# Ordered and throttled weight loads, paired sums of squares, a fixed order for the pool mixer's vector work, and a reworked final norm

A Trainium2 kernel in Tile, reviewed for correctness before it was run.

## The reference

~~~python
import jax, jax.numpy as jnp
from jax import lax
import numpy as np
D_MODEL = 2048
BATCH = 1
SEQ = 256
DEPTH = 2
DEC_BATCH = 8
DEC_SEQ = 4
PAST_LEN = 2048
PAGE_SIZE = 128
N_META = 16
D_A = D_MODEL // 2
D_B = D_MODEL // 2
K_A = 31
K_B = 3
D_IN_EVEN = 2 * D_A + 3 * D_B
POOL_WINDOWS = (2, 4, 8, 16)
N_POOL_GROUPS = 4
D_POOL = D_MODEL // N_POOL_GROUPS
POOL_BUF = 15
D_FF = 4 * D_MODEL
N_EVEN = (DEPTH + 1) // 2
N_ODD = DEPTH // 2
EPS = 1e-6
kernel_name = "hybrid_conv_pool_decoder_step"
def rmsnorm(x, g):
    xf = x.astype(jnp.float32)
    y = xf * lax.rsqrt(jnp.mean(xf * xf, axis=-1, keepdims=True) + EPS)
    return (y * g.astype(jnp.float32)).astype(x.dtype)
def layernorm(x, g, b):
    xf = x.astype(jnp.float32)
    mu = jnp.mean(xf, axis=-1, keepdims=True)
    xc = xf - mu
    y = xc * lax.rsqrt(jnp.mean(xc * xc, axis=-1, keepdims=True) + EPS)
    return (y * g.astype(jnp.float32) + b.astype(jnp.float32)).astype(x.dtype)
def causal_dwconv(x_ext, w):
    c = x_ext.shape[-1]
    return lax.conv_general_dilated(
        x_ext, w[:, None, :].astype(x_ext.dtype), window_strides=(1,), padding='VALID',
        dimension_numbers=('NWC', 'WIO', 'NWC'), feature_group_count=c)
def even_mixer(h, buf_a, buf_b, w_in, conv_a_w, conv_a_b, ln_g, ln_b, conv_b_w, w_out):
    proj = jnp.einsum('nld,de->nle', h, w_in)
    a_val, a_gate, b_gate, c_gate, b_x = jnp.split(
        proj, [D_A, 2 * D_A, 2 * D_A + D_B, 2 * D_A + 2 * D_B], axis=-1)
    a = a_val * jax.nn.sigmoid(a_gate)
    a_ext = jnp.concatenate([buf_a, a], axis=1)
    a_conv = causal_dwconv(a_ext, conv_a_w) + conv_a_b.astype(a.dtype)
    a_out = jax.nn.silu(layernorm(a_conv, ln_g, ln_b))
    v = c_gate * b_x
    v_ext = jnp.concatenate([buf_b, v], axis=1)
    b_out = b_gate * causal_dwconv(v_ext, conv_b_w)
    y = jnp.einsum('nle,ed->nld', jnp.concatenate([a_out, b_out], axis=-1), w_out)
    return y, a_ext[:, -(K_A - 1):], v_ext[:, -(K_B - 1):]
def pool_mixer(h, buf, pos, w_groups, scale):
    l = h.shape[1]
    u_ext = jnp.concatenate([buf, h], axis=1)
    cs = jnp.cumsum(u_ext.astype(jnp.float32), axis=1)
    cs = jnp.pad(cs, ((0, 0), (1, 0), (0, 0)))
    end = cs[:, POOL_BUF + 1:]
    hf = h.astype(jnp.float32)
    outs = []
    for g, w in enumerate(POOL_WINDOWS):
        sl = slice(g * D_POOL, (g + 1) * D_POOL)
        start = cs[:, POOL_BUF + 1 - w:POOL_BUF + 1 - w + l, sl]
        cnt = jnp.minimum(pos + 1, w).astype(jnp.float32)[None, :, None]
        pooled = (end[..., sl] - start) / cnt - hf[..., sl]
        outs.append(jnp.einsum('nlc,cd->nld', pooled, w_groups[g].astype(jnp.float32)))
    y = jnp.concatenate(outs, axis=-1) * scale.astype(jnp.float32)
    return y.astype(h.dtype), u_ext[:, -POOL_BUF:]
def squared_relu_mlp(h, w_up, w_down):
    return jnp.einsum('nlf,fd->nld', jnp.square(jax.nn.relu(jnp.einsum('nld,df->nlf', h, w_up))), w_down)
def trunk(x, pos, bufs_a, bufs_b, bufs_p, norm_mix, norm_mlp, norm_final, w_in_even,
          conv_a_w, conv_a_b, ln_a_g, ln_a_b, conv_b_w, w_out_even, pool_w, pool_scale,
          w_mlp_up, w_mlp_down):
    new_a, new_b, new_p = [], [], []
    for layer in range(DEPTH):
        h = rmsnorm(x, norm_mix[layer])
        if layer % 2 == 0:
            e = layer // 2
            y, na, nb = even_mixer(h, bufs_a[e], bufs_b[e], w_in_even[e], conv_a_w[e], conv_a_b[e],
                                   ln_a_g[e], ln_a_b[e], conv_b_w[e], w_out_even[e])
            new_a.append(na)
            new_b.append(nb)
        else:
            o = layer // 2
            y, npool = pool_mixer(h, bufs_p[o], pos, pool_w[o], pool_scale[o])
            new_p.append(npool)
        x = x + y
        x = x + squared_relu_mlp(rmsnorm(x, norm_mlp[layer]), w_mlp_up[layer], w_mlp_down[layer])
    x = rmsnorm(x, norm_final)
    return x, jnp.stack(new_a), jnp.stack(new_b), jnp.stack(new_p)
def setup_inputs(seed: int = 0) -> dict:
    key = jax.random.key(seed)
    ks = jax.random.split(key, 20)
    def nrm(k, shape, scale):
        return jax.random.normal(k, shape, jnp.float32) * scale
    return {
        "x_prompt": nrm(ks[0], (BATCH, SEQ, D_MODEL), 1.0),
        "x_sample": nrm(ks[1], (DEC_BATCH, DEC_SEQ, D_MODEL), 1.0),
        "state_conv_a": nrm(ks[2], (N_EVEN, DEC_BATCH, K_A - 1, D_A), 0.5),
        "state_conv_b": nrm(ks[3], (N_EVEN, DEC_BATCH, K_B - 1, D_B), 0.5),
        "state_pool": nrm(ks[4], (N_ODD, DEC_BATCH, POOL_BUF, D_MODEL), 1.0),
        "meta_tokens": nrm(ks[5], (N_META, D_MODEL), 1.0),
        "norm_mix": 1.0 + nrm(ks[6], (DEPTH, D_MODEL), 0.02),
        "norm_mlp": 1.0 + nrm(ks[7], (DEPTH, D_MODEL), 0.02),
        "norm_final": 1.0 + nrm(ks[8], (D_MODEL,), 0.02),
        "w_in_even": nrm(ks[9], (N_EVEN, D_MODEL, D_IN_EVEN), D_MODEL ** -0.5),
        "conv_a_w": nrm(ks[10], (N_EVEN, K_A, D_A), K_A ** -0.5),
        "conv_a_b": nrm(ks[11], (N_EVEN, D_A), 0.02),
        "ln_a_g": 1.0 + nrm(ks[12], (N_EVEN, D_A), 0.02),
        "ln_a_b": nrm(ks[13], (N_EVEN, D_A), 0.02),
        "conv_b_w": nrm(ks[14], (N_EVEN, K_B, D_B), K_B ** -0.5),
        "w_out_even": nrm(ks[15], (N_EVEN, D_A + D_B, D_MODEL), (D_A + D_B) ** -0.5),
        "pool_w": nrm(ks[16], (N_ODD, N_POOL_GROUPS, D_POOL, D_POOL), D_POOL ** -0.5),
        "pool_scale": 1.0 + nrm(ks[17], (N_ODD, D_MODEL), 0.02),
        "w_mlp_up": nrm(ks[18], (DEPTH, D_MODEL, D_FF), D_MODEL ** -0.5),
        "w_mlp_down": nrm(ks[19], (DEPTH, D_FF, D_MODEL), D_FF ** -0.5),
    }
def reference(x_prompt, x_sample, state_conv_a, state_conv_b, state_pool, meta_tokens,
              norm_mix, norm_mlp, norm_final, w_in_even, conv_a_w, conv_a_b, ln_a_g, ln_a_b,
              conv_b_w, w_out_even, pool_w, pool_scale, w_mlp_up, w_mlp_down):
    params = (norm_mix, norm_mlp, norm_final, w_in_even, conv_a_w, conv_a_b, ln_a_g, ln_a_b,
              conv_b_w, w_out_even, pool_w, pool_scale, w_mlp_up, w_mlp_down)
    dt = x_prompt.dtype
    meta = jnp.broadcast_to(meta_tokens.astype(dt)[None], (BATCH, N_META, D_MODEL))
    xp = jnp.concatenate([meta, x_prompt], axis=1)
    pos_p = jnp.arange(N_META + SEQ, dtype=jnp.int32)
    zeros_a = [jnp.zeros((BATCH, K_A - 1, D_A), dt) for _ in range(N_EVEN)]
    zeros_b = [jnp.zeros((BATCH, K_B - 1, D_B), dt) for _ in range(N_EVEN)]
    zeros_p = [jnp.zeros((BATCH, POOL_BUF, D_MODEL), dt) for _ in range(N_ODD)]
    yp, new_conv_a_prompt, new_conv_b_prompt, new_pool_prompt = trunk(
        xp, pos_p, zeros_a, zeros_b, zeros_p, *params)
    y_prompt = yp[:, N_META:]
    pos_s = PAST_LEN + jnp.arange(DEC_SEQ, dtype=jnp.int32)
    bufs_a = [state_conv_a[e] for e in range(N_EVEN)]
    bufs_b = [state_conv_b[e] for e in range(N_EVEN)]
    bufs_p = [state_pool[o] for o in range(N_ODD)]
    y_sample, new_conv_a_sample, new_conv_b_sample, new_pool_sample = trunk(
        x_sample, pos_s, bufs_a, bufs_b, bufs_p, *params)
    return (y_prompt, y_sample, new_conv_a_prompt, new_conv_b_prompt, new_pool_prompt,
            new_conv_a_sample, new_conv_b_sample, new_pool_sample)
_drawn_inputs = setup_inputs
def setup_inputs(seed=0):
    import zlib
    import numpy as np
    out = dict(_drawn_inputs(seed))
    spreads = {}
    factors = {'norm_mlp': 2.711,
     'norm_final': 2.865,
     'conv_a_b': 3.691,
     'ln_a_g': 6.508,
     'ln_a_b': 7.031,
     'pool_scale': 6.081}
    for name, (base, spread) in spreads.items():
        noise = np.random.default_rng([zlib.crc32(name.encode()), seed]).standard_normal(out[name].shape)
        drawn = base * np.exp(spread * noise) if base else spread * noise
        out[name] = __import__('jax').numpy.asarray(drawn.astype(out[name].dtype))
    for name, factor in factors.items():
        out[name] = (out[name] * factor).astype(out[name].dtype)
    return out
~~~

## The kernel before

This version passed the check below.

~~~python
from contextlib import ExitStack
import numpy as np
import concourse.bacc as bacc
import concourse.bass as bass
import concourse.tile as tile
from concourse import mybir
from concourse.bass_utils import run_bass_kernel_spmd
from concourse.masks import make_identity
F32 = mybir.dt.float32
F32R = mybir.dt.float32r
AF = mybir.ActivationFunctionType
ALU = mybir.AluOpType
P = 128
D = 2048
NK = D // P
DFF = 4 * D
NMETA, SEQ, NB, NS = 16, 256, 8, 4
TP = NMETA + SEQ
T = TP + NB * NS
TE = T + NB * NS
T1 = T - NMETA
KA, KB = 31, 3
EA = KA - 1 + NS
EB = KB - 1 + NS
XA = KA - 1 + TP
XB = KB - 1 + TP
NI = 8
PB = 15
EP = PB + NS
NBLK = 4
CT, HT, WB = 16, 8, 5
WARM = 9
ST_AT, NI_AT = 24, (52, 60)
LN_AT = (56, 84, 92)
NM_AT = ((60, 66), (96, 104))
NP_AT = (12, 16)
EPS = 1e-6
def grouped(ks, ms, first):
    ks, ms = list(ks), list(ms)
    order = [(k, m) for k in ks for m in ms[:first]]
    return order + [(k, m) for m in ms[first:] for k in ks]
def in_proj_columns():
    a = [[i, NI + i] for i in range(NI)]
    b = [[2 * NI + i, 3 * NI + i, 4 * NI + i] for i in range(NI)]
    order = a[0] + a[1]
    for i in range(NI):
        order += (a[i + 2] if i + 2 < NI else []) + b[i]
    return order
IN_ORDER = grouped(range(NK), in_proj_columns(), 4)
OUT_B_ORDER = grouped(range(NI, NK), range(NK), 6)
OUT_A_ORDER = grouped(range(NI), range(NK), 6)
OUT_ORDER = OUT_B_ORDER + OUT_A_ORDER
GROUPS = (3, 2, 1, 0)
POOL_ORDER = [
    (g, k, m) for g in GROUPS for k, m in grouped(range(4), range(4), 4 if g == GROUPS[0] else 0)
]
CHANNELS = [tuple(range(NK)), [4 * g + k for g in GROUPS for k in range(4)]]
def up_order(layer, j):
    return grouped(CHANNELS[layer], range(j * CT, (j + 1) * CT), UP_FIRST[layer] if j == 0 else 0)
def down_order(layer, j):
    return grouped(range(j * CT, (j + 1) * CT), CHANNELS[1 - layer], 4)
UP_FIRST = (4, 7)
UP_ORDER, DOWN_ORDER = (
    [[x for j in range(NBLK) for x in order(layer, j)] for layer in range(2)]
    for order in (up_order, down_order)
)
C_NMIX, C_NMLP, C_NFIN = 0, 2 * NK, 4 * NK
C_CAB = 5 * NK
C_LNG, C_LNB = C_CAB + NI, C_CAB + 2 * NI
C_PSC = C_LNB + NI
C_CBW = C_PSC + NK
C_CAW = C_CBW + NI * KB
NPAR = C_CAW + NI * KA
def view(ap, dims, offset=0):
    return bass.AP(ap.tensor, ap.offset + offset, [list(ap.ap[0])] + dims)
def trunk(
    tc, xT, par, sa, sb, sp, w_in, w_out, w_pool, w_up, w_down, o_y, o_cap, o_cas, o_cbp, o_cbs,
    o_pold, o_pnew,
):
    nc = tc.nc
    act, dve, pe = nc.scalar, nc.vector, nc.tensor
    ctx = ExitStack()
    const = ctx.enter_context(tc.tile_pool(name="const", bufs=1))
    wpool = ctx.enter_context(tc.tile_pool(name="wpool", bufs=2))
    tmp = ctx.enter_context(tc.tile_pool(name="tmp", bufs=2))
    psum = ctx.enter_context(tc.tile_pool(name="psum", bufs=8, space=bass.MemoryType.PSUM))
    def bank(name):
        return psum.tile([P, 512], F32, tag="mm", name=name)
    pt = const.tile([P, NPAR], F32, name="pt")
    x = const.tile([P, NK, T], F32, name="x")
    ident = const.tile([P, P], F32, name="ident")
    ones = const.tile([P, P], F32, name="ones")
    inv_d = const.tile([P, 1], F32, name="inv_d")
    inv_a = const.tile([P, P], F32, name="inv_a")
    r = [const.tile([P, T], F32, name=f"r{i}") for i in range(2)]
    def halves(pool, name, n):
        return [
            tuple(pool.tile([P, n], F32R, name=f"{name}{p}{k}", bufs=1) for p in "hl")
            for k in range(8)
        ]
    S0, S1, S2 = halves(const, "s0", T), halves(const, "s1", TE), halves(const, "s2", T)
    X0 = S0 + S1
    YC = S0 + S2
    U = S0 + S2
    def pcol(c):
        return pt[:, c : c + 1]
    def split(hi, lo, v, pin=None):
        a = act.copy(hi, v)
        b = dve.tensor_tensor(out=lo, in0=v, in1=hi.bitcast(F32), op=ALU.subtract)
        if pin:
            pin(a)
            pin(b)
    chunks = []
    for w, n in ((w_in, len(IN_ORDER)), (w_out, len(OUT_ORDER))):
        chunks += [w[c] for c in range(n // CT)]
    for layer in range(2):
        if layer:
            chunks += [w_pool[c] for c in range(4)]
        for j in range(NBLK):
            for w in (w_up, w_down):
                chunks += [w[layer][c] for c in range(j * NK, (j + 1) * NK)]
    loaded, ready = [], {}
    LOADS = 4
    def load(upto, parts=(CT,)):
        while len(loaded) < min(upto, len(chunks)):
            c = len(loaded)
            wt = wpool.tile([P, CT * P], F32, tag="wt", name=f"wt{c}", bufs=3)
            loaded.append(wt)
            at = 0
            for n in parts:
                s = slice(at * P, (at + n) * P)
                nc.sync.dma_start(wt[:, s], chunks[c][:, s])
                at += n
                yield
    def run(steps):
        for _ in steps:
            pass
    def feed(upto, parts=(HT,), pin=None):
        while len(ready) < min(upto, len(chunks) * (CT // HT)):
            h = len(ready)
            c, part = divmod(h, CT // HT)
            wh = wpool.tile([P, HT * P], F32R, tag="wh", name=f"wh{h}", bufs=WB)
            wl = wpool.tile([P, HT * P], F32R, tag="wl", name=f"wl{h}", bufs=WB)
            at = 0
            for n in parts:
                s = slice(at * P, (at + n) * P)
                src = loaded[c][:, (part * HT + at) * P : (part * HT + at + n) * P]
                at += n
                with tc.high_priority(None if pin else 800):
                    split(wh[:, s], wl[:, s], src, pin)
                yield
            if part == CT // HT - 1:
                loaded[c] = None
            ready[h] = (wh, wl)
    tiles_done = [0]
    def product(order, moving, n, evac, n_k, hooks={}, hold=True):
        acc, seen, waiting = {}, {}, []
        last = max(hooks) if hooks and hold else 0
        for q, (k, m) in enumerate(order):
            t = tiles_done[0]
            tiles_done[0] += 1
            h, at = divmod(t, HT)
            if at == 0:
                run(load(t // CT + 1 + LOADS))
                run(feed(h + 1 + WB))
            if q in hooks:
                hooks[q]()
            if q >= last:
                for m2 in waiting:
                    evac(m2, acc.pop(m2)[:, :n])
                waiting.clear()
            if m not in acc:
                acc[m] = bank(f"mm{t}")
                seen[m] = 0
            wh, wl = (v[:, at * P : (at + 1) * P] for v in ready[h])
            xh, xl = moving(k)
            for i, (a, b) in enumerate(((wh, xh), (wh, xl), (wl, xh))):
                pe.matmul(
                    acc[m][:, :n],
                    a,
                    b,
                    start=seen[m] == 0 and i == 0,
                    stop=seen[m] == n_k - 1 and i == 2,
                )
            seen[m] += 1
            if seen[m] == n_k:
                if q < last:
                    waiting.append(m)
                else:
                    evac(m, acc.pop(m)[:, :n])
    def scale_x(m, cols, g0, dst, pin=None):
        xm = x[:, m, cols]
        n = xm.shape[-1]
        hi, lo = dst[m][0][:, :n], dst[m][1][:, :n]
        a = act.activation(hi, xm, AF.Copy, scale=pcol(g0 + m))
        b = dve.scalar_tensor_tensor(
            out=lo, in0=xm, scalar=pcol(g0 + m), in1=hi.bitcast(F32), op0=ALU.mult, op1=ALU.subtract
        )
        if pin:
            pin(a)
            pin(b)
        return (a if pin else b).ins
    def square(v, s2, first, by=dve):
        n = v.shape[-1]
        if first:
            act.activation(s2[:, :n], v, AF.Square)
        else:
            sq = tmp.tile([P, T], F32, tag="sq", name="sq")[:, :n]
            act.activation(sq, v, AF.Square)
            by.tensor_tensor(out=s2[:, :n], in0=s2[:, :n], in1=sq, op=ALU.add)
    def new_sum():
        return tmp.tile([P, T], F32, tag="ssum", name="ssum")
    def rsqrt_mean(sums, n, inv, name):
        q = n // 4
        mean = bank(f"{name}_mean")
        for i, v in enumerate(sums):
            for c in range(4):
                pe.matmul(
                    mean[:q, c : c + 1], v[:, c * q : (c + 1) * q], inv[:, :1],
                    start=i == 0 and c == 0, stop=i == len(sums) - 1 and c == 3,
                )
        w = [tmp.tile([P, 4], F32, tag=f"n{i}", name=f"{name}{i}")[:q, :] for i in range(3)]
        diag = tmp.tile([P, T], F32, tag="diag", name=f"{name}_diag", bufs=1)[:q, :n]
        with tc.high_priority():
            v, s, e = w
            dve.tensor_scalar(out=v, in0=mean[:q, :4], scalar1=EPS, scalar2=None, op0=ALU.add)
            act.activation(s, v, AF.Sqrt)
            dve.reciprocal(s, s)
            dve.tensor_tensor(out=e, in0=s, in1=s, op=ALU.mult)
            dve.scalar_tensor_tensor(
                out=e, in0=e, scalar=-0.5, in1=v, op0=ALU.mult, op1=ALU.mult
            )
            dve.scalar_tensor_tensor(out=s, in0=e, scalar=1.5, in1=s, op0=ALU.add, op1=ALU.mult)
            dve.tensor_tensor(
                out=diag.rearrange("p (c t) -> p c t", c=4),
                in0=view(ident[:q, :], [[0, 4], [1, q]]),
                in1=view(s, [[1, 4], [0, q]]),
                op=ALU.mult,
            )
        def spread():
            out = bank(f"{name}_r")[:, :n]
            pe.matmul(out, ones[:q, :], diag, start=True, stop=True)
            return out
        return spread
    def norm_hooks(at, stat, use):
        kept = []
        return {at[0]: lambda: kept.append(stat()), at[1]: lambda: use(kept[0]())}
    act.dma_start(x[:, 0, :], xT[:, 0, :])
    act.dma_start(pt[:, :NK], par[:, :NK])
    first = load(1, (2, 2, 4, 4, 4))
    next(first)
    next(first)
    for k in range(1, 4):
        nc.sync.dma_start(x[:, k, :], xT[:, k, :])
        next(first)
    run(first)
    nc.gpsimd.memset(ones, 1.0)
    tc.keep_in_program_order(act.activation(r[1][:, :1], ones[:, :1], AF.Copy, scale=ones[:, :1]))
    for c in range(1, 4):
        first = load(1 + c, (8, 8))
        for k in (4 * c, 4 * c + 2):
            nc.sync.dma_start(x[:, k : k + 2, :], xT[:, k : k + 2, :])
            next(first)
        run(first)
    warm = bank("warm")
    for i in range(WARM):
        pe.matmul(warm[:, :P], ones, ones, start=True, stop=True)
    nc.gpsimd.memset(inv_d, 1.0 / D)
    nc.gpsimd.memset(inv_a, 1.0 / (NI * P))
    make_identity(nc, ident)
    allc = slice(0, T)
    s2 = new_sum()
    pin = tc.keep_in_program_order
    with tc.high_priority():
        for m in range(2 * WB):
            ins = scale_x(m, allc, C_NMIX, X0, pin)
            if m == 3:
                begun = ins
            if m % 2 == 0:
                first = feed(m // 2 + 1, (4, 4) if m else (2, 2, 4), pin)
                next(first)
                if m == 0:
                    next(first)
            else:
                run(first)
    for m in range(2 * WB, NK):
        scale_x(m, allc, C_NMIX, X0)
    with tc.issue_after(begun):
        for m in range(NK):
            square(x[:, m, :], s2, m == 0, nc.gpsimd)
    p0 = ExitStack()
    cp = p0.enter_context(tc.tile_pool(name="conv", bufs=2))
    rsq = cp.tile([P, T], F32, name="rsq", bufs=1)
    conv = [cp.tile([P, T], F32, name=f"conv{i}", bufs=1) for i in range(NI)]
    hs = cp.tile([P, NI, NB, EA], F32, name="hs", bufs=1)
    hv = cp.tile([P, NI, NB, EB], F32, name="hv", bufs=1)
    atail = cp.tile([P, NI, KA - 1], F32, name="atail", bufs=1)
    vtail = cp.tile([P, NI, KB - 1], F32, name="vtail", bufs=1)
    held = {}
    csum = []
    def batches(ap):
        return ap.rearrange("p (b e) -> p b e", b=NB)
    def kept_rows(i):
        wc = C_CAW + i * KA
        prod = cp.tile([P, NB * NS * (KA - 1)], F32, tag="prod", name=f"prod{i}", bufs=1)
        dve.tensor_tensor(
            out=prod.rearrange("p (b j k) -> p b j k", b=NB, j=NS),
            in0=view(hs[:, i, 0, :], [[EA, NB], [1, NS], [1, KA - 1]]),
            in1=view(pt[:, wc : wc + 1], [[0, NB], [0, NS], [1, KA - 1]]),
            op=ALU.mult,
        )
        dve.tensor_reduce(
            out=conv[i][:, TP:], in_=prod.rearrange("p (t k) -> p t k", k=KA - 1), op=ALU.add,
            axis=mybir.AxisListType.X,
        )
        act.activation(conv[i][:, TP:], conv[i][:, TP:], AF.Identity, bias=pcol(C_CAB + i))
    def mixer_a(i):
        vt, sg = held.pop(i), held.pop(NI + i)
        ext = cp.tile([P, XA], F32, tag="ext", name=f"ext{i}", bufs=3)
        nc.gpsimd.memset(ext[:, : KA - 1], 0.0)
        new = hs[:, i, :, KA - 1 :]
        with tc.high_priority():
            dve.tensor_tensor(out=ext[:, KA - 1 :], in0=vt[:, :TP], in1=sg[:, :TP], op=ALU.mult)
            dve.tensor_tensor(
                out=new, in0=batches(vt[:, TP:]), in1=batches(sg[:, TP:]), op=ALU.mult
            )
        cv = conv[i]
        wc = C_CAW + i * KA
        act.activation(
            cv[:, :TP], ext[:, :TP], AF.Identity, scale=pcol(wc), bias=pcol(C_CAB + i)
        )
        act.copy(atail[:, i, :], ext[:, TP:])
        cs = batches(cv[:, TP:])
        for d in range(NS):
            dve.scalar_tensor_tensor(
                out=cs[:, :, d:], in0=new[:, :, : NS - d], scalar=pcol(wc + KA - 1 - d),
                in1=cs[:, :, d:], op0=ALU.mult, op1=ALU.add,
            )
        for k in range(1, KA):
            lo = KA - 1 - k
            dve.scalar_tensor_tensor(
                out=cv[:, lo:TP], in0=ext[:, k + lo : k + TP], scalar=pcol(wc + k),
                in1=cv[:, lo:TP], op0=ALU.mult, op1=ALU.add,
            )
        if i == 0:
            csum.append(new_sum())
            act.copy(csum[0], cv)
        else:
            dve.tensor_tensor(out=csum[0], in0=csum[0], in1=cv, op=ALU.add)
    def mixer_b(i, ps):
        bt, c2 = held.pop(2 * NI + i), held.pop(3 * NI + i)
        ext = cp.tile([P, XB], F32, tag="vext", name=f"vext{i}")
        nc.gpsimd.memset(ext[:, : KB - 1], 0.0)
        es = hv[:, i]
        with tc.high_priority():
            dve.tensor_tensor(out=ext[:, KB - 1 :], in0=ps[:, :TP], in1=c2[:, :TP], op=ALU.mult)
            dve.tensor_tensor(
                out=es[:, :, KB - 1 :], in0=batches(ps[:, TP:]), in1=batches(c2[:, TP:]),
                op=ALU.mult,
            )
        act.copy(vtail[:, i, :], ext[:, TP:])
        cv = cp.tile([P, T], F32, tag="vconv", name=f"vconv{i}")
        cs = batches(cv[:, TP:])
        wc = C_CBW + i * KB
        act.activation(cv[:, :TP], ext[:, :TP], AF.Copy, scale=pcol(wc))
        act.activation(cs, es[:, :, :NS], AF.Copy, scale=pcol(wc))
        for k in range(1, KB):
            for o, e in ((cv[:, :TP], ext[:, k : k + TP]), (cs, es[:, :, k : k + NS])):
                dve.scalar_tensor_tensor(
                    out=o, in0=e, scalar=pcol(wc + k), in1=o, op0=ALU.mult, op1=ALU.add
                )
        dve.tensor_tensor(out=cv, in0=cv, in1=bt, op=ALU.mult)
        split(YC[NI + i][0], YC[NI + i][1], cv)
    def evac_in(m, ps):
        kind, i = divmod(m, NI)
        if kind == 4:
            mixer_b(i, ps)
            return
        t = cp.tile([P, T], F32, tag=f"in{kind}", name=f"in{m}")
        by = rsq if kind == 3 else r[0]
        with tc.high_priority():
            dve.tensor_tensor(out=t, in0=ps, in1=by, op=ALU.mult)
            if kind == 1:
                act.activation(t, t, AF.Sigmoid)
        held[m] = t
        if kind == 1:
            mixer_a(i)
    def norm_in(rn):
        with tc.high_priority():
            act.copy(r[0], rn)
            ins = dve.tensor_tensor(out=rsq, in0=r[0], in1=r[0], op=ALU.mult)
        with tc.issue_after(ins.ins):
            for i in range(NI):
                kept_rows(i)
    def states():
        nc.sync.dma_start(pt[:, NK:], par[:, NK:])
        nc.sync.dma_start(hs, sa)
        nc.sync.dma_start(hv, sb)
    product(
        IN_ORDER, lambda k: [v[:, :T] for v in X0[k]], T, evac_in, NK,
        {ST_AT: states,
         **norm_hooks(NI_AT, lambda: rsqrt_mean([s2], T, inv_d, "ni"), norm_in)},
    )
    vs = new_sum()
    def center():
        nc.gpsimd.dma_start(o_cap, atail)
        nc.gpsimd.dma_start(o_cas, hs)
        nc.gpsimd.dma_start(o_cbp, vtail)
        nc.gpsimd.dma_start(o_cbs, hv)
        mean = bank("mean_a")[:, :T]
        pe.matmul(mean, inv_a, csum[0], start=True, stop=True)
        for i in range(NI):
            dve.tensor_tensor(out=conv[i], in0=conv[i], in1=mean, op=ALU.subtract)
            square(conv[i], vs, i == 0)
    def layernorm(rn):
        rl = cp.tile([P, T], F32, tag="rl", name="rl", bufs=1)
        act.copy(rl, rn)
        for i in range(NI):
            dve.tensor_tensor(out=conv[i], in0=conv[i], in1=rl, op=ALU.mult)
            z = cp.tile([P, T], F32, tag="in0", name=f"z{i}")
            sg = cp.tile([P, T], F32, tag="in1", name=f"sg{i}")
            gb = dict(scale=pcol(C_LNG + i), bias=pcol(C_LNB + i))
            act.activation(sg, conv[i], AF.Sigmoid, **gb)
            act.activation(z, conv[i], AF.Identity, **gb)
            dve.tensor_tensor(out=z, in0=z, in1=sg, op=ALU.mult)
            split(YC[i][0], YC[i][1], z)
    def add_x(m, ps, cols=allc):
        dve.tensor_tensor(out=x[:, m, cols], in0=x[:, m, cols], in1=ps, op=ALU.add)
    product(
        OUT_B_ORDER, lambda k: YC[k], T, add_x, NI,
        {LN_AT[0]: center,
         **norm_hooks(LN_AT[1:], lambda: rsqrt_mean([vs], T, inv_a, "nl"), layernorm)}, False,
    )
    p0.close()
    p1 = ctx.enter_context(tc.tile_pool(name="mlp", bufs=2))
    X1 = S1 + halves(p1, "s3", TE)
    part = p1.tile([P, NK, NB * NS], F32, name="part", bufs=1)
    htail = p1.tile([P, NK, PB + NB * NS], F32, name="htail", bufs=1)
    s2 = new_sum()
    def evac_out(m, ps):
        add_x(m, ps)
        scale_x(m, allc, C_NMLP, X1)
        square(x[:, m, :], s2, m == 0)
    product(OUT_A_ORDER, lambda k: YC[k], T, evac_out, NI)
    def mlp(layer, cols, s2, rt, last, extra=None):
        n = cols.stop - cols.start
        def evac_up(m, ps):
            a = p1.tile([P, T], F32, tag="a", name=f"a{m}")[:, :n]
            u = p1.tile([P, T], F32, tag="u", name=f"u{m}")[:, :n]
            dve.scalar_tensor_tensor(
                out=a, in0=ps, scalar=0.0, in1=rt[:, :n], op0=ALU.max, op1=ALU.mult
            )
            act.activation(u, a, AF.Square)
            split(*(v[:, :n] for v in U[m % CT]), u)
        def norm(rn):
            act.copy(rt[:, :n], rn)
        for j in range(NBLK):
            product(
                up_order(layer, j), lambda k: [v[:, :n] for v in X1[k]], n, evac_up, NK,
                norm_hooks(
                    NM_AT[layer], lambda: rsqrt_mean([s2], n, inv_d, f"nm{layer}"), norm
                )
                if j == 0
                else {},
            )
            if j == 0 and extra:
                extra()
            def evac_down(m, ps, j=j):
                add_x(m, ps, cols)
                if j == NBLK - 1:
                    last(m)
            product(
                down_order(layer, j), lambda k: [v[:, :n] for v in U[k % CT]], n, evac_down, CT
            )
    def pool_state():
        with tc.tile_pool(name="kept", bufs=1) as kp:
            kept = kp.tile([P, NK, NB * PB], F32, name="kept")
            nc.sync.dma_start(kept, sp)
            nc.gpsimd.dma_start(o_pold, kept)
            nc.gpsimd.memset(part, 0.0)
            for g in range(4):
                w = 2 << g
                for j in range(min(NS, w - 1)):
                    lo = max(0, PB + j - w + 1)
                    dve.tensor_reduce(
                        out=view(part[:, 4 * g, :], [[NS, 4 * NB]], j),
                        in_=view(kept[:, 4 * g, :], [[PB, 4 * NB], [1, PB - lo]], lo),
                        op=ALU.add, axis=mybir.AxisListType.X,
                    )
            for k in range(NK):
                split(X1[k][0][:, T:], X1[k][1][:, T:], part[:, k, :])
    s2b = new_sum()
    def last_0(m):
        scale_x(m, allc, C_NMIX + NK, X1)
        square(x[:, m, :], s2b, m == CHANNELS[1][0])
    mlp(0, allc, s2, r[1], last_0, pool_state)
    tail = slice(T - NB * NS - PB, T)
    live = slice(NMETA, T)
    p2 = ExitStack()
    pp = p2.enter_context(tc.tile_pool(name="win", bufs=2))
    def norm_pool(rn):
        act.copy(r[0], rn)
        act.copy(htail, x[:, :, tail])
    def new_rows():
        nt = PB + NB * NS
        dve.tensor_tensor(
            out=htail, in0=htail, in1=view(r[0][:, tail], [[0, NK], [1, nt]]), op=ALU.mult
        )
        dve.tensor_tensor(
            out=htail, in0=htail,
            in1=view(pt[:, C_NMIX + NK : C_NMIX + 2 * NK], [[1, NK], [0, nt]]), op=ALU.mult,
        )
        nc.gpsimd.dma_start(o_pnew, htail)
    s2c = new_sum()
    zs, scaled = {}, {}
    def evac_pool(gm, ps):
        g, m = gm
        if m == 0:
            zs[g] = pp.tile([P, 4, TE], F32, tag="z", name=f"z{g}")
        act.activation(zs[g][:, m, :], ps, AF.Copy, scale=pcol(C_PSC + 4 * g + m))
        if m == 3:
            pool_group(g, zs.pop(g))
    def pool_group(g, z):
        w = 2 << g
        four = slice(4 * g, 4 * g + 4)
        zt = z[:, :, :T]
        dve.tensor_tensor(out=zt, in0=zt, in1=view(r[0], [[0, 4], [1, T]]), op=ALU.mult)
        dve.tensor_tensor(
            out=x[:, four, live], in0=x[:, four, live], in1=z[:, :, live], op=ALU.subtract
        )
        src = z
        for step in range(g + 1):
            d = 1 << step
            dst = pp.tile([P, 4, T], F32, tag=f"win{step % 2}", name=f"win{g}_{step}", bufs=1)
            lo = NMETA if step == g else 2 * d - 1
            dve.tensor_tensor(
                out=dst[:, :, lo:TP], in0=src[:, :, lo:TP], in1=src[:, :, lo - d : TP - d],
                op=ALU.add,
            )
            src = dst
        dve.tensor_tensor(
            out=dst[:, :, TP:], in0=z[:, :, TP:T], in1=z[:, :, T:], op=ALU.add
        )
        for d in range(1, NS if g else 2):
            o = view(dst[:, 0, :], [[T, 4], [NS, NB], [1, NS - d]], TP + d)
            dve.tensor_tensor(
                out=o, in0=o, in1=view(z[:, 0, :], [[TE, 4], [NS, NB], [1, NS - d]], TP), op=ALU.add
            )
        for m in range(4 * g, 4 * g + 4):
            dve.scalar_tensor_tensor(
                out=x[:, m, live], in0=dst[:, m % 4, live], scalar=1.0 / w, in1=x[:, m, live],
                op0=ALU.mult, op1=ALU.add,
            )
            scaled[m] = scale_x(m, live, C_NMLP + NK, X1)
            square(x[:, m, live], s2c, m == CHANNELS[1][0])
    product(
        [(4 * g + k, (g, m)) for g, k, m in POOL_ORDER], lambda k: X1[k], TE, evac_pool, 4,
        norm_hooks(NP_AT, lambda: rsqrt_mean([s2b], T, inv_d, "np"), norm_pool),
    )
    s2d = [new_sum(), new_sum()]
    def rows_out():
        with tc.issue_after(scaled[CHANNELS[1][-1]]):
            new_rows()
    def last_1(m):
        end = m == NK - 1
        square(x[:, m, live], s2d[end], end or m == 0)
    mlp(1, live, s2c, r[1], last_1, rows_out)
    p2.close()
    rf = rsqrt_mean([v[:, :T1] for v in s2d], T1, inv_d, "nf")()
    op = ctx.enter_context(tc.tile_pool(name="outp", bufs=1))
    at = 0
    for q, n in enumerate((1, 1) + (2,) * 7):
        y = op.tile([P, n, T1], F32, name=f"y{q}")
        for k in range(n):
            dve.scalar_tensor_tensor(
                out=y[:, k, :], in0=x[:, at + k, live], scalar=pcol(C_NFIN + at + k), in1=rf,
                op0=ALU.mult, op1=ALU.mult,
            )
        (nc.sync if q % 2 else nc.scalar).dma_start(o_y[:, at : at + n, :], y)
        at += n
    ctx.close()
def tiles_in_order(w, order):
    kt, mt = w.shape[0] // P, w.shape[1] // P
    t = w.reshape(kt, P, mt, P)
    ks, ms = np.array([k for k, _ in order]), np.array([m for _, m in order])
    t = t.transpose(0, 2, 1, 3)[ks, ms]
    return np.ascontiguousarray(
        t.reshape(-1, CT, P, P).transpose(0, 2, 1, 3)
    ).reshape(-1, P, CT * P)
def channels(a):
    a = np.moveaxis(np.asarray(a), -1, 0)
    return np.moveaxis(a.reshape(-1, P, *a.shape[1:]), 1, 0)
_OUTS = [
    ("o_y", (P, NK, T1)),
    ("o_cap", (P, NI, KA - 1)),
    ("o_cas", (P, NI, NB, EA)),
    ("o_cbp", (P, NI, KB - 1)),
    ("o_cbs", (P, NI, NB, EB)),
    ("o_pold", (P, NK, NB * PB)),
    ("o_pnew", (P, NK, PB + NB * NS)),
]
def kernel(
    x_prompt, x_sample, state_conv_a, state_conv_b, state_pool, meta_tokens, norm_mix, norm_mlp,
    norm_final, w_in_even, conv_a_w, conv_a_b, ln_a_g, ln_a_b, conv_b_w, w_out_even, pool_w,
    pool_scale, w_mlp_up, w_mlp_down,
):
    xs = np.concatenate([meta_tokens, x_prompt[0], x_sample.reshape(NB * NS, D)], axis=0)
    xT = channels(xs)
    par = np.concatenate(
        [
            *(channels(a) for a in (*norm_mix, *norm_mlp, norm_final)),
            *(channels(a[0]) for a in (conv_a_b, ln_a_g, ln_a_b, pool_scale)),
            channels(conv_b_w[0]).reshape(P, NI * KB),
            channels(conv_a_w[0]).reshape(P, NI * KA),
        ],
        axis=1,
    )
    pad = lambda a: np.pad(a, ((0, 0), (0, NS), (0, 0)))
    sa = channels(pad(state_conv_a[0]))
    sb = channels(pad(state_conv_b[0]))
    sp = channels(state_pool[0]).reshape(P, NK, NB * PB)
    w_pool = np.concatenate(
        [
            tiles_in_order(pool_w[0, g], [(k, m) for q, k, m in POOL_ORDER if q == g])
            for g in GROUPS
        ]
    )
    arrays = {
        "xT": xT,
        "par": par,
        "sa": sa,
        "sb": sb,
        "sp": sp,
        "w_in": tiles_in_order(w_in_even[0], IN_ORDER),
        "w_out": tiles_in_order(w_out_even[0], OUT_ORDER),
        "w_pool": w_pool,
        "w_up": np.stack([tiles_in_order(w, o) for w, o in zip(w_mlp_up, UP_ORDER)]),
        "w_down": np.stack([tiles_in_order(w, o) for w, o in zip(w_mlp_down, DOWN_ORDER)]),
    }
    arrays = {k: np.ascontiguousarray(v) for k, v in arrays.items()}
    nc = bacc.Bacc("TRN2", target_bir_lowering=False, num_devices=1)
    args = {
        k: nc.dram_tensor(k, v.shape, mybir.dt.from_np(v.dtype), kind="ExternalInput").ap()
        for k, v in arrays.items()
    }
    for k, shape in _OUTS:
        args[k] = nc.dram_tensor(k, shape, F32, kind="ExternalOutput").ap()
    with tile.TileContext(nc) as tc:
        trunk(tc, **args)
    got = run_bass_kernel_spmd(nc, [arrays], core_ids=[0]).results[0]
    def rows(a):
        return np.ascontiguousarray(a.transpose(2, 1, 0)).reshape(a.shape[2], -1)
    y = rows(got["o_y"])
    y_prompt = y[:SEQ].reshape(1, SEQ, D)
    y_sample = y[SEQ:].reshape(NB, NS, D)
    new_ca_p = rows(got["o_cap"]).reshape(1, 1, KA - 1, -1)
    new_cb_p = rows(got["o_cbp"]).reshape(1, 1, KB - 1, -1)
    new_ca_s = rows(got["o_cas"].reshape(P, NI, -1)).reshape(1, NB, EA, -1)[:, :, NS:]
    new_cb_s = rows(got["o_cbs"].reshape(P, NI, -1)).reshape(1, NB, EB, -1)[:, :, NS:]
    kept = rows(got["o_pold"]).reshape(1, NB, PB, D)
    new = rows(got["o_pnew"])
    new_pp = new[:PB].reshape(1, 1, PB, D)
    new_ps = np.concatenate([kept[:, :, NS:], new[PB:].reshape(1, NB, NS, D)], axis=2)
    return y_prompt, y_sample, new_ca_p, new_cb_p, new_pp, new_ca_s, new_cb_s, new_ps
~~~

## The change

The change keeps the opening loads in a fixed order with about 1000 KB in flight, and moves the state loads and the first norm later to match. Sums of squares are taken over two channel blocks per instruction and folded once, which halves the instruction count. The pool mixer's vector work is chained group by group with a third `z` buffer, and scratch tiles move to shorter-lived pools to make room. The final norm's gain is applied to `x` as each block finishes, so that the tail is one multiply by the reciprocal root per output tile.

~~~diff
--- before.py
+++ after.py
@@ -28,10 +28,11 @@
 PB = 15
 EP = PB + NS
 NBLK = 4
 CT, HT, WB = 16, 8, 5
-WARM = 9
-ST_AT, NI_AT = 24, (52, 60)
+WARM = 7
+ST_AT, NI_AT = 48, (60, 68)
+FLIGHT = 1000
 LN_AT = (56, 84, 92)
 NM_AT = ((60, 66), (96, 104))
 NP_AT = (12, 16)
 EPS = 1e-6
@@ -109,8 +110,24 @@
         b = dve.tensor_tensor(out=lo, in0=v, in1=hi.bitcast(F32), op=ALU.subtract)
         if pin:
             pin(a)
             pin(b)
+    flight = []
+    def in_turn(dma, kb):
+        def after(ins, kind):
+            tc.add_manual_dep(
+                dma.ins, ins.name, mybir.DependencyInfo(kind, mybir.DependencyReason.DATA),
+                reason="in turn",
+            )
+        if flight:
+            after(flight[-1][0], mybir.DependencyClass.NoSync)
+        flight.append((dma.ins, kb))
+        ahead = 0
+        for ins, size in reversed(flight):
+            ahead += size
+            if kb and ahead > FLIGHT:
+                after(ins, mybir.DependencyClass.Sync)
+                break
     chunks = []
     for w, n in ((w_in, len(IN_ORDER)), (w_out, len(OUT_ORDER))):
         chunks += [w[c] for c in range(n // CT)]
     for layer in range(2):
@@ -128,9 +145,10 @@
             loaded.append(wt)
             at = 0
             for n in parts:
                 s = slice(at * P, (at + n) * P)
-                nc.sync.dma_start(wt[:, s], chunks[c][:, s])
+                dma = nc.sync.dma_start(wt[:, s], chunks[c][:, s])
+                in_turn(dma, 64 * n if len(parts) > 1 else 0)
                 at += n
                 yield
     def run(steps):
         for _ in steps:
@@ -198,19 +216,26 @@
         )
         if pin:
             pin(a)
             pin(b)
-        return (a if pin else b).ins
-    def square(v, s2, first, by=dve):
-        n = v.shape[-1]
+        return a if pin else b
+    def square(v, s2, first):
         if first:
-            act.activation(s2[:, :n], v, AF.Square)
+            act.activation(s2, v, AF.Square)
         else:
-            sq = tmp.tile([P, T], F32, tag="sq", name="sq")[:, :n]
+            sq = tmp.tile([P, 2, T], F32, tag="sq", name="sq")
+            sq = sq[:, : v.shape[1], : v.shape[2]] if len(v.shape) == 3 else sq[:, 0, : v.shape[1]]
             act.activation(sq, v, AF.Square)
-            by.tensor_tensor(out=s2[:, :n], in0=s2[:, :n], in1=sq, op=ALU.add)
+            dve.tensor_tensor(out=s2, in0=s2, in1=sq, op=ALU.add)
     def new_sum():
-        return tmp.tile([P, T], F32, tag="ssum", name="ssum")
+        return tmp.tile([P, 2, T], F32, tag="ssum", name="ssum")
+    def fold(s2, n=T):
+        dve.tensor_tensor(out=s2[:, 0, :n], in0=s2[:, 0, :n], in1=s2[:, 1, :n], op=ALU.add)
+    def squares(m, cols, s2, first, last):
+        n = cols.stop - cols.start
+        square(x[:, m - 1 : m + 1, cols], s2[:, :, :n], first)
+        if last:
+            fold(s2, n)
     def rsqrt_mean(sums, n, inv, name):
         q = n // 4
         mean = bank(f"{name}_mean")
         for i, v in enumerate(sums):
@@ -250,17 +275,17 @@
     first = load(1, (2, 2, 4, 4, 4))
     next(first)
     next(first)
     for k in range(1, 4):
-        nc.sync.dma_start(x[:, k, :], xT[:, k, :])
+        in_turn(nc.sync.dma_start(x[:, k, :], xT[:, k, :]), 152)
         next(first)
     run(first)
     nc.gpsimd.memset(ones, 1.0)
     tc.keep_in_program_order(act.activation(r[1][:, :1], ones[:, :1], AF.Copy, scale=ones[:, :1]))
     for c in range(1, 4):
         first = load(1 + c, (8, 8))
         for k in (4 * c, 4 * c + 2):
-            nc.sync.dma_start(x[:, k : k + 2, :], xT[:, k : k + 2, :])
+            in_turn(nc.sync.dma_start(x[:, k : k + 2, :], xT[:, k : k + 2, :]), 304)
             next(first)
         run(first)
     warm = bank("warm")
     for i in range(WARM):
@@ -274,9 +299,9 @@
     with tc.high_priority():
         for m in range(2 * WB):
             ins = scale_x(m, allc, C_NMIX, X0, pin)
             if m == 3:
-                begun = ins
+                begun = ins.ins
             if m % 2 == 0:
                 first = feed(m // 2 + 1, (4, 4) if m else (2, 2, 4), pin)
                 next(first)
                 if m == 0:
@@ -285,10 +310,10 @@
                 run(first)
     for m in range(2 * WB, NK):
         scale_x(m, allc, C_NMIX, X0)
     with tc.issue_after(begun):
-        for m in range(NK):
-            square(x[:, m, :], s2, m == 0, nc.gpsimd)
+        for m in range(1, NK, 2):
+            squares(m, allc, s2, m == 1, m == NK - 1)
     p0 = ExitStack()
     cp = p0.enter_context(tc.tile_pool(name="conv", bufs=2))
     rsq = cp.tile([P, T], F32, name="rsq", bufs=1)
     conv = [cp.tile([P, T], F32, name=f"conv{i}", bufs=1) for i in range(NI)]
@@ -342,9 +367,9 @@
                 out=cv[:, lo:TP], in0=ext[:, k + lo : k + TP], scalar=pcol(wc + k),
                 in1=cv[:, lo:TP], op0=ALU.mult, op1=ALU.add,
             )
         if i == 0:
-            csum.append(new_sum())
+            csum.append(new_sum()[:, 0])
             act.copy(csum[0], cv)
         else:
             dve.tensor_tensor(out=csum[0], in0=csum[0], in1=cv, op=ALU.add)
     def mixer_b(i, ps):
@@ -392,17 +417,17 @@
         with tc.issue_after(ins.ins):
             for i in range(NI):
                 kept_rows(i)
     def states():
-        nc.sync.dma_start(pt[:, NK:], par[:, NK:])
-        nc.sync.dma_start(hs, sa)
-        nc.sync.dma_start(hv, sb)
+        in_turn(nc.sync.dma_start(pt[:, NK:], par[:, NK:]), 0)
+        in_turn(nc.sync.dma_start(hs, sa), 0)
+        in_turn(nc.sync.dma_start(hv, sb), 0)
     product(
         IN_ORDER, lambda k: [v[:, :T] for v in X0[k]], T, evac_in, NK,
         {ST_AT: states,
-         **norm_hooks(NI_AT, lambda: rsqrt_mean([s2], T, inv_d, "ni"), norm_in)},
+         **norm_hooks(NI_AT, lambda: rsqrt_mean([s2[:, 0]], T, inv_d, "ni"), norm_in)},
     )
-    vs = new_sum()
+    vs = new_sum()[:, 0]
     def center():
         nc.gpsimd.dma_start(o_cap, atail)
         nc.gpsimd.dma_start(o_cas, hs)
         nc.gpsimd.dma_start(o_cbp, vtail)
@@ -433,21 +458,23 @@
     )
     p0.close()
     p1 = ctx.enter_context(tc.tile_pool(name="mlp", bufs=2))
     X1 = S1 + halves(p1, "s3", TE)
-    part = p1.tile([P, NK, NB * NS], F32, name="part", bufs=1)
     htail = p1.tile([P, NK, PB + NB * NS], F32, name="htail", bufs=1)
     s2 = new_sum()
     def evac_out(m, ps):
         add_x(m, ps)
         scale_x(m, allc, C_NMLP, X1)
-        square(x[:, m, :], s2, m == 0)
+        if m % 2:
+            squares(m, allc, s2, m == 1, m == NK - 1)
     product(OUT_A_ORDER, lambda k: YC[k], T, evac_out, NI)
     def mlp(layer, cols, s2, rt, last, extra=None):
         n = cols.stop - cols.start
+        held = ExitStack()
+        ap = held.enter_context(tc.tile_pool(name=f"act{layer}", bufs=2))
         def evac_up(m, ps):
-            a = p1.tile([P, T], F32, tag="a", name=f"a{m}")[:, :n]
-            u = p1.tile([P, T], F32, tag="u", name=f"u{m}")[:, :n]
+            a = ap.tile([P, T], F32, tag="a", name=f"a{m}")[:, :n]
+            u = ap.tile([P, T], F32, tag="u", name=f"u{m}")[:, :n]
             dve.scalar_tensor_tensor(
                 out=a, in0=ps, scalar=0.0, in1=rt[:, :n], op0=ALU.max, op1=ALU.mult
             )
             act.activation(u, a, AF.Square)
@@ -457,9 +484,9 @@
         for j in range(NBLK):
             product(
                 up_order(layer, j), lambda k: [v[:, :n] for v in X1[k]], n, evac_up, NK,
                 norm_hooks(
-                    NM_AT[layer], lambda: rsqrt_mean([s2], n, inv_d, f"nm{layer}"), norm
+                    NM_AT[layer], lambda: rsqrt_mean([s2[:, 0, :n]], n, inv_d, f"nm{layer}"), norm
                 )
                 if j == 0
                 else {},
             )
@@ -471,11 +498,13 @@
                     last(m)
             product(
                 down_order(layer, j), lambda k: [v[:, :n] for v in U[k % CT]], n, evac_down, CT
             )
+        held.close()
     def pool_state():
         with tc.tile_pool(name="kept", bufs=1) as kp:
             kept = kp.tile([P, NK, NB * PB], F32, name="kept")
+            part = kp.tile([P, NK, NB * NS], F32, name="part")
             nc.sync.dma_start(kept, sp)
             nc.gpsimd.dma_start(o_pold, kept)
             nc.gpsimd.memset(part, 0.0)
             for g in range(4):
@@ -491,9 +520,10 @@
                 split(X1[k][0][:, T:], X1[k][1][:, T:], part[:, k, :])
     s2b = new_sum()
     def last_0(m):
         scale_x(m, allc, C_NMIX + NK, X1)
-        square(x[:, m, :], s2b, m == CHANNELS[1][0])
+        if m % 2:
+            squares(m, allc, s2b, m == CHANNELS[1][1], m == CHANNELS[1][-1])
     mlp(0, allc, s2, r[1], last_0, pool_state)
     tail = slice(T - NB * NS - PB, T)
     live = slice(NMETA, T)
     p2 = ExitStack()
@@ -511,73 +541,94 @@
             in1=view(pt[:, C_NMIX + NK : C_NMIX + 2 * NK], [[1, NK], [0, nt]]), op=ALU.mult,
         )
         nc.gpsimd.dma_start(o_pnew, htail)
     s2c = new_sum()
-    zs, scaled = {}, {}
+    zs, scaled, queue = {}, {}, []
+    def queued(ins):
+        if queue:
+            tc.add_manual_dep(
+                ins.ins, queue[-1].name,
+                mybir.DependencyInfo(
+                    mybir.DependencyClass.NoSync, mybir.DependencyReason.DATA
+                ),
+                reason="groups in order",
+            )
+        queue.append(ins.ins)
+        return ins
     def evac_pool(gm, ps):
         g, m = gm
         if m == 0:
-            zs[g] = pp.tile([P, 4, TE], F32, tag="z", name=f"z{g}")
+            zs[g] = pp.tile([P, 4, TE], F32, tag="z", name=f"z{g}", bufs=3)
         act.activation(zs[g][:, m, :], ps, AF.Copy, scale=pcol(C_PSC + 4 * g + m))
         if m == 3:
             pool_group(g, zs.pop(g))
     def pool_group(g, z):
         w = 2 << g
         four = slice(4 * g, 4 * g + 4)
         zt = z[:, :, :T]
-        dve.tensor_tensor(out=zt, in0=zt, in1=view(r[0], [[0, 4], [1, T]]), op=ALU.mult)
-        dve.tensor_tensor(
-            out=x[:, four, live], in0=x[:, four, live], in1=z[:, :, live], op=ALU.subtract
-        )
+        queued(dve.tensor_tensor(out=zt, in0=zt, in1=view(r[0], [[0, 4], [1, T]]), op=ALU.mult))
         src = z
         for step in range(g + 1):
             d = 1 << step
             dst = pp.tile([P, 4, T], F32, tag=f"win{step % 2}", name=f"win{g}_{step}", bufs=1)
             lo = NMETA if step == g else 2 * d - 1
-            dve.tensor_tensor(
+            queued(dve.tensor_tensor(
                 out=dst[:, :, lo:TP], in0=src[:, :, lo:TP], in1=src[:, :, lo - d : TP - d],
                 op=ALU.add,
-            )
+            ))
             src = dst
-        dve.tensor_tensor(
+        queued(dve.tensor_tensor(
             out=dst[:, :, TP:], in0=z[:, :, TP:T], in1=z[:, :, T:], op=ALU.add
-        )
+        ))
         for d in range(1, NS if g else 2):
             o = view(dst[:, 0, :], [[T, 4], [NS, NB], [1, NS - d]], TP + d)
-            dve.tensor_tensor(
+            queued(dve.tensor_tensor(
                 out=o, in0=o, in1=view(z[:, 0, :], [[TE, 4], [NS, NB], [1, NS - d]], TP), op=ALU.add
-            )
+            ))
+        queued(dve.tensor_tensor(
+            out=x[:, four, live], in0=x[:, four, live], in1=z[:, :, live], op=ALU.subtract
+        ))
+        for m in (0, 2):
+            xm = x[:, 4 * g + m : 4 * g + m + 2, live]
+            queued(dve.scalar_tensor_tensor(
+                out=xm, in0=dst[:, m : m + 2, live], scalar=1.0 / w, in1=xm,
+                op0=ALU.mult, op1=ALU.add,
+            ))
         for m in range(4 * g, 4 * g + 4):
-            dve.scalar_tensor_tensor(
-                out=x[:, m, live], in0=dst[:, m % 4, live], scalar=1.0 / w, in1=x[:, m, live],
-                op0=ALU.mult, op1=ALU.add,
-            )
-            scaled[m] = scale_x(m, live, C_NMLP + NK, X1)
-            square(x[:, m, live], s2c, m == CHANNELS[1][0])
+            ins = scale_x(m, live, C_NMLP + NK, X1)
+            scaled[m] = ins.ins
+            queued(ins)
     product(
         [(4 * g + k, (g, m)) for g, k, m in POOL_ORDER], lambda k: X1[k], TE, evac_pool, 4,
-        norm_hooks(NP_AT, lambda: rsqrt_mean([s2b], T, inv_d, "np"), norm_pool),
+        norm_hooks(NP_AT, lambda: rsqrt_mean([s2b[:, 0]], T, inv_d, "np"), norm_pool),
     )
+    p2.close()
+    for m in CHANNELS[1][1::2]:
+        squares(m, live, s2c, m == CHANNELS[1][1], m == CHANNELS[1][-1])
     s2d = [new_sum(), new_sum()]
     def rows_out():
         with tc.issue_after(scaled[CHANNELS[1][-1]]):
             new_rows()
     def last_1(m):
-        end = m == NK - 1
-        square(x[:, m, live], s2d[end], end or m == 0)
+        if m >= NK - 2:
+            square(x[:, m, live], s2d[m == NK - 1][:, 0, :T1], m == NK - 1)
+        elif m % 2:
+            squares(m, live, s2d[0], m == 1, m == NK - 3)
+        act.activation(x[:, m, live], x[:, m, live], AF.Copy, scale=pcol(C_NFIN + m))
     mlp(1, live, s2c, r[1], last_1, rows_out)
-    p2.close()
-    rf = rsqrt_mean([v[:, :T1] for v in s2d], T1, inv_d, "nf")()
+    spread = rsqrt_mean([v[:, 0, :T1] for v in s2d], T1, inv_d, "nf")
+    idle = bank("idle")
+    for i in range(6):
+        pin(pe.matmul(idle[:, :P], ones, ones, start=True, stop=True))
+    rf = spread()
     op = ctx.enter_context(tc.tile_pool(name="outp", bufs=1))
     at = 0
-    for q, n in enumerate((1, 1) + (2,) * 7):
+    for q, n in enumerate((1, 1, 2, 4, 4, 2, 1, 1)):
         y = op.tile([P, n, T1], F32, name=f"y{q}")
-        for k in range(n):
-            dve.scalar_tensor_tensor(
-                out=y[:, k, :], in0=x[:, at + k, live], scalar=pcol(C_NFIN + at + k), in1=rf,
-                op0=ALU.mult, op1=ALU.mult,
-            )
-        (nc.sync if q % 2 else nc.scalar).dma_start(o_y[:, at : at + n, :], y)
+        dve.tensor_tensor(
+            out=y, in0=x[:, at : at + n, live], in1=view(rf, [[0, n], [1, T1]]), op=ALU.mult
+        )
+        (nc.scalar if q % 2 else nc.sync).dma_start(o_y[:, at : at + n, :], y)
         at += n
     ctx.close()
 def tiles_in_order(w, order):
     kt, mt = w.shape[0] // P, w.shape[1] // P
~~~

## The check

The check is the build for the chip, then a run in the instruction-level simulator with its race detector on. The run must end, and the outputs must be finite and agree with the reference within bounds. The ways it can end:

A. it passes
B. a data race: two accesses to the same memory (SBUF, PSUM or DRAM) that nothing orders, a PSUM bank conflict among them
C. a semaphore race: a wait that different increments can meet, or an increment or clear that is not ordered with a wait and can change what the wait sees
D. deadlock or hang: instructions wait on each other for ever, whether the build finds the cycle, the simulator stops, or the run times out
E. NaN or inf turns up in an output or on the way
F. wrong values: finite, but they differ from the reference by more than the check allows
G. a read of memory that was never written or still holds another tile's data, or an access out of bounds
H. the build refuses the kernel: no space, an operand or instruction that the hardware rules do not allow, or a check of the builder such as low-precision accumulation
I. the chip stops the program with an error

## The review, before the run

**Final norm (least trust).** `last_1(m)` now does two things to `x`. It squares, by pairs, through `elif m % 2: squares(m, live, s2d[0], ...)`, which reads `x[:, m - 1 : m + 1, cols]`. It then always runs `act.activation(x[:, m, live], x[:, m, live], AF.Copy, scale=pcol(C_NFIN + m))`, in place.

The evacuation order settles what each square sees. `down_order(1, 3)` is `grouped(..., CHANNELS[0], 4)`, and that product has no hooks. Blocks therefore finish 0, 1, 2, ..., 15, each evacuated at once.

- At m=0 no square is taken, and `x[:, 0]` is multiplied by the final gain.
- At m=1 the pair 0 and 1 is squared, with block 0 already scaled.
- The same holds for pairs (2,3) up to (12,13), so blocks 0, 2, 4, 6, 8, 10 and 12 enter the sum with their gain.
- Blocks 14 and 15 are squared singly before their own scaling, and odd blocks are also squared before theirs. These are right.

Tile tracks the dependency faithfully, so this is an ordered read of the wrong value, not a race. The reference takes the mean of the unscaled `x`.

The size depends on `norm_final`. Gains near 1 would almost hide it. Here the inputs multiply `norm_final` by 2.865, so seven blocks of sixteen weigh about 8.21 each. With blocks of similar energy the mean is (7 × 8.21 + 9) / 16 ≈ 4.15 times too large. The reciprocal root is then about 0.49 of its proper value. `y_prompt` and `y_sample` come out finite at about half size, while the state outputs are untouched.

**Other paired sums.** `last_0`, `evac_out` and the opening loop do not alter `x` between the two blocks of a pair, because `scale_x` writes `X0` or `X1`. The first and last flags match the orders: 13 first and 3 last for `CHANNELS[1]`, and 1 and 15 otherwise. `fold` precedes block 14's add into row 0 of `s2d[0]`. Every read slice (`[:, 0, :n]`) was written.

**Load order.** `in_turn` links each DMA only to earlier ones, so the chain has no cycle of its own. Chunk 3 needs chunk 0's `wt` slot (three buffers). That slot is freed by the pinned splits of halves 0 and 1, which wait for chunk 0, the early `x` blocks and the gains in `pt`, not for a later chunk. `x[:, 14:16]` queues behind chunk 3 but is first needed at q=56. The state loads at q=48 are traced before their readers at q=68.

**PSUM.** The first four accumulators finish at q=60 to 63 and wait for q=68. With the next column, `ni_mean`, `ni_r` and `warm`, at most eight one-bank slots are wanted. `idle` is written and never read, like `warm`. The `spread` matmul uses a bank of its own.

**SBUF.** The widest point is the pool mixer:
- const: 85440 bytes per partition
- weights: 65536
- tmp: 11136
- mlp: 24512
- win, with three `z`: 25856

The total is 212480. The Trainium skill's page "SBUF — State Buffer" gives about 208 KiB usable, which is 212992. It is tight but fits, because `part` and the `a`/`u` tiles left the long-lived pool. The conv phase needs 207424. Pools close in stack order: `held` before `p2` opens, and `p2` before `act1`.

**Pool chain.** `queued` holds only DVE instructions, in trace order. The single-buffered `win0` and `win1` are reused in that same order. Moving the subtraction after the window sums is safe, since nothing writes `z` after its first multiply. The two-block `scalar_tensor_tensor` has matching [P, 2, 288] shapes.

**`ssum` slots.** There are eight allocations over two buffers, and each reuse follows the earlier sum's last read by a norm. `s2d[0]` and `s2d[1]` replace `s2b` and `s2c`, both consumed by then.

**Output.** `y` multiplies `x` in SBUF by `rf` in PSUM, so there is one PSUM input. The block counts (1, 1, 2, 4, 4, 2, 1, 1) sum to 16.

Chances: A 2%, B 1%, C 0.5%, D 2%, E 0.5%, F 91%, G 0.5%, H 2%, I 0.5%.

Forecast: F

## The result

The version gave wrong values.

~~~text
output 0 (1, 256, 2048): relative error 5.077e-01 (under 2e-2 is asked for); farthest at (0, 236, 1787): 7.086614608764648 for 14.425827980041504
output 1 (8, 4, 2048): relative error 5.091e-01 (under 2e-2 is asked for); farthest at (7, 3, 1643): -5.939574241638184 for -12.370882034301758
output 2 (1, 1, 30, 1024): relative error 5.298e-07 (under 2e-2 is asked for); farthest at (0, 0, 6, 573): 1.2046436071395874 for 1.2046409845352173
output 3 (1, 1, 2, 1024): relative error 6.608e-07 (under 2e-2 is asked for); farthest at (0, 0, 1, 97): 4.162844181060791 for 4.162839889526367
output 4 (1, 1, 15, 2048): relative error 1.025e-06 (under 2e-2 is asked for); farthest at (0, 0, 11, 9): 0.03636373579502106 for 0.03635960444808006
output 5 (1, 8, 30, 1024): relative error 2.110e-07 (under 2e-2 is asked for); farthest at (0, 5, 28, 45): -1.8753315210342407 for -1.875334620475769
output 6 (1, 8, 2, 1024): relative error 6.545e-07 (under 2e-2 is asked for); farthest at (0, 0, 0, 261): -8.363987922668457 for -8.363978385925293
output 7 (1, 8, 15, 2048): relative error 4.470e-07 (under 2e-2 is asked for); farthest at (0, 7, 14, 924): -0.18219490349292755 for -0.1821907013654709
~~~

## Why

**The fault.** `last_1` takes the sum of squares for the final norm from a tensor that it is also scaling in place. The pair is squared only at an odd block, by `squares(m, live, s2d[0], m == 1, m == NK - 3)`, and `squares` reads `x[:, m - 1 : m + 1, cols]`. The scaling runs on every call, with no condition: `act.activation(x[:, m, live], x[:, m, live], AF.Copy, scale=pcol(C_NFIN + m))`.

**Order of events.** The last down product follows `down_order(1, 3)`, has no hooks, and finishes blocks 0 to 15 in turn.

- The call for block 0 squares nothing and scales `x[:, 0]`. The call for block 1 squares blocks 0 and 1 and then scales block 1.
- The same happens up to the pair 12 and 13, so seven blocks (0, 2, ..., 12) are squared with the gain already in them.
- Odd blocks up to 13 are squared before their own scaling. Blocks 14 and 15 take the `m >= NK - 2` branch and are also squared first. These nine enter correctly.

Tile keeps these accesses of `x` in code order, and the result printed is a comparison of values.

**Arithmetic.** `norm_final` is near 1 times 2.865, so a scaled block's squares weigh about 8.21. With equal energy per block the mean is (7 × 8.21 + 9) / 16 ≈ 4.15 times too large, and the reciprocal root is about 0.491 of its value. That predicts a relative error of 0.509; the run gave 5.077e-01 and 5.091e-01. Six scaled blocks would give about 0.480, eight about 0.534, and all sixteen about 0.651. The printed farthest elements are at 0.491 and 0.480 of the reference; the factor varies by token with how energy is spread over blocks.

**Repair.** None is shown. The smallest is to scale a block only after the square that reads it (not run):

~~~python
def last_1(m):
    if m >= NK - 2:
        square(x[:, m, live], s2d[m == NK - 1][:, 0, :T1], m == NK - 1)
    elif m % 2:
        squares(m, live, s2d[0], m == 1, m == NK - 3)
    done = (m,) if m >= NK - 2 else (m - 1, m) if m % 2 else ()
    for k in done:
        act.activation(x[:, k, live], x[:, k, live], AF.Copy, scale=pcol(C_NFIN + k))
~~~

Each block is still scaled exactly once before the output loop reads it. This cures the cause, because all sixteen squares then see unscaled `x`.

**What has nothing to do with it.** Outputs 2 to 7 agree to about 1e-6 or better. They rest on the opening loads with `in_turn`, the later `ST_AT` and `NI_AT`, and the paired sums of the opening `s2`. Outputs 4 and 7 also rest on the `s2` summed in `evac_out` and on `s2b`. None of these lines is at fault.

**Not settled.** The reordered pool work, `s2c` and the second MLP reach only outputs 0 and 1. An error there that is small beside 0.5 could hide under this one. A run of the repaired version would show whether those outputs then meet 2e-2.

## On a chip

The fault would do the same harm on a chip: `y_prompt` and `y_sample` would come out at about half size, with no error raised. This rests on the code, since already scaled blocks are read, in code order; no chip run is shown.

## The review in hindsight

The review named the fault and its letter. The deciding step was to follow `last_1` call by call instead of reading it as one operation: "At m=0 no square is taken, and `x[:, 0]` is multiplied by the final gain", and then to see that the call at m=1 squares block 0 as well.

The second step was to size the effect from the inputs. The factor 2.865 on `norm_final` turned a difference that gains near 1 would almost hide into a factor of about 0.49. Counting seven blocks, with 14 and 15 excepted, gave a number that the run matches closely.

It also compared `last_0`, `evac_out` and the opening loop and found that their scaling writes `X0` or `X1` and not `x`. That is what sets `last_1` apart, and the clean outputs 4 and 7 agree for the first layer. The values that the reordered pool work gives are not confirmed by this run, because only the two failing outputs take values from it.

## What to carry to other kernels

When a reduction is changed from one block per call to two, list what each call writes between the first block's arrival and the pair's read. An in-place scaling that runs on every call of the same callback changes the first block of each pair before it is counted. Automatic dependency tracking keeps conflicting accesses in code order, so such a fault shows as wrong values and not as a race. Work the size out from the actual input ranges: gains near 1 would almost hide what a factor of 2.865 makes plain.
